# A change to a kernel

A Trainium2 kernel in Tile for eight cores. Each change is traced through the code before it is run; then its result is given, and at the end why.

## The inputs

From the reference program:

~~~python
D_MODEL = 1024
BATCH = 1
SEQ = 512
DEPTH = 2
HEAD_DIM = 64
MIX_WIDTH = D_MODEL
N_HEADS_TOTAL = MIX_WIDTH // HEAD_DIM
N_HEADS_DIFF = N_HEADS_TOTAL // 4
N_HEADS_DIL = (N_HEADS_TOTAL - N_HEADS_DIFF) // 2
N_HEADS_NA = N_HEADS_TOTAL - N_HEADS_DIFF - N_HEADS_DIL
DIFF_QK_DIM = HEAD_DIM // 2
DIL_PATTERNS = ((128, 1), (512, 4), (2048, 16))
GRID_W = 64
NA_KH = 8
NA_KW = 16
D_FF = 2816
CONV_W = 3
ROPE_THETA = 10000.0
Q_BLOCK = 128
EPS = 1e-6
NEG = -1e30
kernel_name = "hybrid_diff_dilated_neighborhood_encoder"
_drawn_inputs = setup_float32
def setup_float32(seed: int = 0) -> dict:
    key = jax.random.key(0)
    ks = jax.random.split(key, 16)
    D = D_MODEL
    def nrm(k, shape, s):
        return jax.random.normal(k, shape, jnp.float32) * s
    return {
        "x": nrm(ks[0], (BATCH, SEQ, D), 1.0),
        "c": nrm(ks[1], (BATCH, D), 1.0),
        "w_ada": nrm(ks[2], (DEPTH, D, 6 * D), 0.5 * D ** -0.5),
        "b_ada": nrm(ks[3], (DEPTH, 6 * D), 0.02),
        "g_attn": 1.0 + nrm(ks[4], (DEPTH, D), 0.02),
        "w_in": nrm(ks[5], (DEPTH, D, 3 * MIX_WIDTH), D ** -0.5),
        "diff_lambda": nrm(ks[6], (DEPTH, 4, DIFF_QK_DIM), 0.1),
        "diff_subln": 1.0 + nrm(ks[7], (DEPTH, HEAD_DIM), 0.02),
        "na_rpb": nrm(ks[8], (DEPTH, N_HEADS_NA, 2 * NA_KH - 1, 2 * NA_KW - 1), 0.1),
        "w_out": nrm(ks[9], (DEPTH, MIX_WIDTH, D), MIX_WIDTH ** -0.5),
        "g_ffn": 1.0 + nrm(ks[10], (DEPTH, D), 0.02),
        "w_up": nrm(ks[11], (DEPTH, D, 2 * D_FF), D ** -0.5),
        "conv_w": nrm(ks[12], (DEPTH, CONV_W, D_FF), CONV_W ** -0.5),
        "conv_b": nrm(ks[13], (DEPTH, D_FF), 0.02),
        "w_down": nrm(ks[14], (DEPTH, D_FF, D), D_FF ** -0.5),
        "g_final": 1.0 + nrm(ks[15], (D,), 0.02),
    }
def setup_float32(seed=0):
    import zlib
    import numpy as np
    out = dict(_drawn_inputs(seed))
    spreads = {}
    factors = {'g_attn': 8.0,
     'diff_lambda': 8.0,
     'diff_subln': 8.0,
     'na_rpb': 8.0,
     'g_ffn': 6.884,
     'conv_b': 8.0,
     'g_final': 2.849}
    for name, (base, spread) in spreads.items():
        noise = np.random.default_rng([zlib.crc32(name.encode()), seed]).standard_normal(out[name].shape)
        drawn = base * np.exp(spread * noise) if base else spread * noise
        out[name] = __import__('jax').numpy.asarray(drawn.astype(out[name].dtype))
    for name, factor in factors.items():
        out[name] = (out[name] * factor).astype(out[name].dtype)
    return out
def setup_inputs():
    return {k: jnp.asarray(v).astype(jnp.bfloat16) for k, v in setup_float32(0).items()}
~~~

## The kernel

This version passes the check below. Parts that the changes do not touch are left out, as marked.

~~~python
import math
import numpy as np
import concourse.bass as bass
from concourse import mybir
BF = mybir.dt.bfloat16
F16 = mybir.dt.float16
F32 = mybir.dt.float32
ALU = mybir.AluOpType
ACT = mybir.ActivationFunctionType
AX = mybir.AxisListType
NEG = -1e30
GROUPS = [list(range(8))]
EPS = 1e-6
FL = 1088
P_A = ((0, 240), (240, 512))
P_B = ((0, 256), (256, 512))
P_D = ((0, 240), (240, 512))
F_CUTS = (((0, 120), (120, 240)), ((240, 331), (331, 422), (422, 512)))
# ... lines 19 to 32 left out
def _tables():
# ... lines 34 to 68 left out
    st = np.clip(col - 8, 0, 48)
# ... lines 70 to 77 left out
def kernel(tc, ins, outs):
    nc = tc.nc
    pe, dve, act, pool, sp = nc.tensor, nc.vector, nc.scalar, nc.gpsimd, nc.sync
    tab_np, base_np, cm_np = _tables()
    it = nc.inline_tensor
    d_tab = it(tab_np.astype(np.float32), name="t_tab")
    d_base = it(_bf(base_np), name="t_base")
    d_cm = it(_bf(cm_np), name="t_cm")
    d_id = it(np.eye(128, dtype=np.float32), name="t_id")
    d_anti = it(_bf(np.eye(128)[::-1]), name="t_anti")
    pid = sp.partition_id()
    hiA = pid >> 2
    hiB = (pid + 2) >> 3
    import contextlib
    with contextlib.ExitStack() as st:
        wp = st.enter_context(tc.sbuf_pool(name="wts", bufs=1))
        wk = st.enter_context(tc.sbuf_pool(name="wrk", bufs=2))
        ps = st.enter_context(tc.psum_pool(name="ps", bufs=6))
        pt = st.enter_context(tc.psum_pool(name="pt", bufs=2))
        scr = [nc.dram_tensor(f"toep{l}", (2, 8, FL), BF, kind="Internal") for l in range(2)]
        def T(shape, dt, name, tag=None):
            return wp.tile(shape, dt, name=name, tag=tag or name)
        def W(shape, dt, tag, bufs=None):
# ... lines 101 to 159 stand in the diff
        pool.dma_start(out=subl[:], in_=ins["diff_subln"].rearrange("(o l) f -> o l f", o=1).to_broadcast([128, 2, 64]))
        pool.dma_start(out=vec[14:16], in_=ins["g_ffn"][:, :])
        pool.dma_start(out=vec[16:17], in_=ins["g_final"].rearrange("(a f) -> a f", a=1))
# ... lines 163 to 168 stand in the diff
        def load_rest(l):
            wout[l] = T([128, 8, 128], BF, f"wout{l}", "wout")
            wup[l] = T([128, 8, 2, 352], BF, f"wup{l}", "wup")
            wdn[l] = T([128, 3, 1024], BF, f"wdn{l}", "wdn")
            w = ins["w_out"][l]
            sp.dma_start(out=wout[l][0:64, 0:4], in_=w[0:256].rearrange("(r p) f -> p r f", p=64))
            sp.dma_start(out=wout[l][0:64, 4:8], in_=w[768:1024].rearrange("(r p) f -> p r f", p=64))
            sp.dma_start(out=wout[l][64:128, 0:8], in_=w[256:768].rearrange("(r p) f -> p r f", p=64))
            src = ins["w_up"][l].rearrange("(r p) (s e f) -> p r s e f", p=128, s=2, e=8)
            for s in range(2):
                sp.dma_start(out=wup[l][:, :, s], in_=src[:, :, s, bass.ds(pid, 1), :].rearrange("p r e f -> p r (e f)"))
            w = ins["w_down"][l]
            sp.dma_start(out=wdn[l][:, 0:2], in_=w[0:256].rearrange("(k p) f -> p k f", p=128))
            sp.dma_start(out=wdn[l][0:96, 2], in_=w[256:352])
# ... lines 183 to 188 stand in the diff
        dve.memset(ones_h[:], 1.0)
        ones_f = T([128, 128], F32, "ones_f")
        dve.memset(ones_f[:], 1.0)
        mhalf = T([128, 8], F32, "mhalf")
        dve.memset(mhalf[:], -0.5)
        cf, th = T([128, 8], F32, "cf"), T([128, 8], F32, "th")
        act.activation(th[:], c_sb[:], ACT.Tanh, scale=0.5)
        dve.tensor_scalar(cf[:], c_sb[:], 0.5, None, ALU.mult)
        cs = T([128, 2, 8], F16, "cs")
        csf = T([128, 8], F32, "csf")
        dve.scalar_tensor_tensor(csf[:], th[:], 1.0, cf[:], ALU.add, ALU.mult)
# ... lines 200 to 215 stand in the diff
            s2 = W([128, 12], F32, "ada2", 2)
            dve.tensor_copy(s2[:, 0:2 * len(chunks)], a[:, 0:2 * len(chunks)])
            for n_, i in enumerate(chunks):
                dve.scalar_tensor_tensor(mod[l][:, i:i + 1], s2[:, 2 * n_:2 * n_ + 1], vc[:, 6 * l + i:6 * l + i + 1], s2[:, 2 * n_ + 1:2 * n_ + 2], ALU.add, ALU.add)
                if i in (1, 4):
                    k = 0 if i == 1 else 1
                    dve.scalar_tensor_tensor(gsc[l][:, k:k + 1], mod[l][:, i:i + 1], 1.0, vc[:, 12 + 2 * k + l:13 + 2 * k + l], ALU.add, ALU.mult)
        def gather(dst, src, pat, stream):
            with tc.collective(replica_groups=GROUPS, shared_outs=[d[:] for d in dst], sems=len(dst), stream=stream) as cc:
                for d, s, p_, sem in zip(dst, src, pat, cc.sems):
# ... lines 226 to 246 stand in the diff
        rstd0 = T([128, 512], F32, "rstd0")
        drms0 = T([128, 4, 128], F16, "drms0")
        rp0 = mm()
        for t in range(4):
            dg_ = W([128, 128], F32, "dg32")
            dve.tensor_scalar(dg_[:], ident[:], rcol0[:, t:t + 1], None, ALU.mult)
            pe.matmul(rp0[:, 128 * t:128 * t + 128], lhsT=ones_f[:], rhs=dg_[:], start=True, stop=True)
            dve.tensor_scalar(drms0[:, t], id16[:], rms0[:, t:t + 1], None, ALU.mult)
        act.activation(rstd0[:], rp0[:], ACT.Copy)
# ... lines 256 to 263 left out
        cwc = T([128, 3, 8], F32, "cwc")
        X = T([128, 512], F32, "X")
        def small_consts():
            p = pt.tile([128, 4, 128], BF, tag="tp", name="tpv2")
# ... lines 268 to 289 left out
            p = pt.tile([128, 4, 128], BF, tag="tp", name="tpo")
# ... lines 291 to 294 left out
        def late_mods_a():
            ada(0, (2, 4, 3, 5))
            for i in (3, 4, 2, 5):
                load_ada(1, i)
        def late_mods_b():
            ada(1, (0, 1, 3, 4, 2, 5))
            shs = T([128, 3], F16, "shs")
            dve.tensor_copy(shs[:, 0:1], mod[0][:, 3:4])
            dve.tensor_copy(shs[:, 1:2], mod[1][:, 0:1])
            dve.tensor_copy(shs[:, 2:3], mod[1][:, 3:4])
            gather([shg], [shs], [AG], "s0")
        def ffn_bias(l):
            b = mm()
            for s in range(2):
                for k, (o, n) in enumerate(CHS):
                    for r in range(8):
                        pe.matmul(b[0:n, 3 * s + k:3 * s + k + 1], lhsT=wup[l][:, r, s, o:o + n], rhs=shg[:, r, 2 * l:2 * l + 1], start=r == 0, stop=r == 7)
            bgu = T([128, 6], F32, f"bgu{l}")
            nbg = T([128, 3], F32, f"nbg{l}")
            cb = T([128, 3], F32, f"cb{l}")
            cd = T([128, 9, 128], F16, f"cd{l}", "cd")
            g = T([128, 3, 514], F16, f"g{l}", "g")
            for k, (o, n) in enumerate(CHS):
                dve.tensor_copy(bgu[0:n, k:k + 1], b[0:n, k:k + 1])
                dve.tensor_copy(bgu[0:n, 3 + k:4 + k], b[0:n, 3 + k:4 + k])
                dve.tensor_scalar(nbg[0:n, k:k + 1], bgu[0:n, k:k + 1], -1.0, None, ALU.mult)
                dve.tensor_copy(g[0:n, k, 0:1], nbg[0:n, k:k + 1])
                dve.tensor_copy(g[0:n, k, 513:514], nbg[0:n, k:k + 1])
                ws = W([128, 1], F32, "wsum", 3)
# ... lines 324 to 330 stand in the diff
            for r in range(8):
                pe.matmul(b[:, 0:384], lhsT=sh(r).to_broadcast([128, 128]), rhs=win[l][:, r], start=r == 0, stop=r == 7)
            o = T([128, 384], F16, f"bqkv{l}", "bqkv")
            act.activation(o[:], b[:, 0:384], ACT.Copy)
            return o
        def rope(l, q, s0, s1, dst):
            n = s1 - s0
            dt = F32 if l == 0 else F16
            t1, t2 = W([128, 512], dt, "t1"), W([128, 512], dt, "t2")
            dve.tensor_tensor(t1[:, 0:n], q[:, s0:s1], cosr[:, s0:s1], ALU.mult)
            dve.tensor_tensor(t2[:, 0:n], q[:, s0:s1], sinr[:, s0:s1], ALU.mult)
            pe.matmul(dst[:, s0:s1], lhsT=(ident if l == 0 else id16)[:], rhs=t1[:, 0:n], start=True, stop=False)
            pe.matmul(dst[:, s0:s1], lhsT=rotT if l == 0 else rot16[:], rhs=t2[:, 0:n], start=False, stop=True)
        def vt(l, vq, rb, s0, s1):
            dve.tensor_tensor(vT[:, s0:s1], vq[:, s0:s1], rb, ALU.mult)
        def v_tiles(v):
            tp = pt.tile([128, 4, 128], F16, tag="tp", name="tpvt")
            for k in range(4):
                pe.transpose(tp[:, k], vT[:, 128 * k:128 * k + 128], id16[:])
            act.activation(v[:], tp[:], ACT.Copy)
        def attn_a(l, t, kst, qs):
            sl = slice(128 * t, 128 * t + 128)
            bo = 384 - 128 * t
            es = []
            nm = W([128, 3], F32, "nm", 4)
            sm = W([128, 3], F32, "sm", 4)
            for u in range(3):
                s = mm()
                slot = 0 if u < 2 else 1
                if u != 1:
                    pe.matmul(s[:], lhsT=anti[:], rhs=toep[l][:, slot, bo:bo + 512], start=True, stop=False)
                pe.matmul(s[:], lhsT=qs[u][:, sl], rhs=kst[slot][:], start=u == 1, stop=True)
                dve.tensor_reduce(nm[:, u:u + 1], s[:], AX.X, ALU.max, negate=True)
                e = W([128, 512], F16, "e", 7)
                act.activation(e[:], s[:], ACT.Exp, bias=nm[:, u:u + 1], accum_out=sm[:, u:u + 1])
                es.append(e)
            return es, sm
        def attn_b(l, t, st_, v, oT, off):
            es, sm = st_
            sl = slice(128 * t - off, 128 * t - off + 128)
            rc = W([128, 3], F32, "rc", 4)
            dve.reciprocal(rc[:], sm[:])
            d0, d1 = W([128, 128], F16, "d0", 3), W([128, 128], F16, "d1", 3)
            dve.tensor_scalar(d0[:], id16[:], rc[:, 0:1], None, ALU.mult)
            dve.tensor_scalar(d1[:], id16[:], rc[:, 1:2], lamn[:, l:l + 1], ALU.mult, ALU.mult)
            tb = pt.tile([128, 4, 128], F16, tag="tp", name="tpb")
# ... lines 377 to 379 left out
            dve.tensor_copy(pB[:], tb[:])
            ta = mm()
            for k in range(4):
                ks = slice(128 * k, 128 * k + 128)
                pe.matmul(ta[:, ks], lhsT=es[0][:, ks], rhs=d0[:], start=True, stop=False)
                pe.matmul(ta[:, ks], lhsT=es[1][:, ks], rhs=d1[:], start=False, stop=True)
            pA = W([128, 4, 128], F16, "pT", 4)
            act.activation(pA[:], ta[:].rearrange("p (a b) -> p a b", a=4), ACT.Copy)
            o = mm()
# ... lines 389 to 394 stand in the diff
            ss = W([128, 1], F32, "oss", 2)
            act.activation(sq[:], o[:, 0:64], ACT.Square, accum_out=ss[:])
            f1 = W([128, 1], F32, "f1", 2)
            dve.tensor_scalar(f1[:], ss[:], 1.0 / 64, EPS, ALU.mult, ALU.add)
            pool.tensor_tensor(f1[:], f1[:], mexp[:], ALU.pow)
            dve.scalar_tensor_tensor(o16[:, 0:64], o[:, 0:64], f1[:], gv[:, l], ALU.mult, ALU.mult)
            tp = pt.tile([128, 4, 128], F16, tag="tp", name="tpo2")
            pe.transpose(tp[:, 0], o16[:], id16[:])
            act.activation(oT[:, sl], tp[:, 0], ACT.Copy)
        def norm_send(l, kind, s0, s1, stream):
            n = s1 - s0
            nt = (n + 127) // 128
            nm = f"{l}{kind}{s0}"
# ... lines 408 to 443 stand in the diff
                dve.tensor_tensor(rm[:, 0:nt], ms[:, 0:nt], rc[:, 0:nt], ALU.mult)
# ... lines 445 to 452 stand in the diff
            dve.tensor_scalar(xg[:, 0:n], X[:, s0:s1], vc[:, 16:17], None, ALU.mult)
            xq = W([128, 272], BF, "xsq1")
            act.activation(xq[:, 0:n], X[:, s0:s1], ACT.Square)
            q, q2 = mm(), mm()
            fs32 = T([128, nt, 66], F32, f"fs{i}")
            fs = fs32[:].bitcast(F16)
            dve.memset(fs32[:], 0.0)
            for k, (a, b) in enumerate(cuts):
                a, b = a - s0, b - s0
                pe.transpose(q[0:b - a, 128 * k:128 * k + 128], xg[:, a:b], ident[:])
                pe.matmul(q2[0:b - a, k:k + 1], lhsT=xq[:, a:b], rhs=ones_b[:, 0:1], start=True, stop=True)
            for k, (a, b) in enumerate(cuts):
                m = b - a
                if k % 2:
                    act.activation(fs[0:m, k, 0:128], q[0:m, 128 * k:128 * k + 128], ACT.Copy)
                else:
                    dve.tensor_copy(fs[0:m, k, 0:128], q[0:m, 128 * k:128 * k + 128])
# ... lines 470 to 475 stand in the diff
            dve.tensor_reduce(ssf[:, 0:nt], fv[:, :, :, 64].rearrange("p r t -> p t r"), AX.X, ALU.add)
            dve.tensor_scalar(ssf[:, 0:nt], ssf[:, 0:nt], EPS, None, ALU.add)
            pool.tensor_tensor(rf[:, 0:nt], ssf[:, 0:nt], mhalf[:, 0:nt], ALU.pow)
            for k, (a, b) in enumerate(cuts):
                m = b - a
                ot = W([128, 8, 128], BF, "ot", 3)
                if k % 2:
                    act.activation(ot[0:m], fh[0:m, :, k, 0:128], ACT.Copy, scale=rf[0:m, k:k + 1])
                else:
                    dve.tensor_scalar(ot[0:m], fh[0:m, :, k, 0:128], rf[0:m, k:k + 1], None, ALU.mult)
                (sp, act)[k % 2].dma_start(out=outs[0][0, a:b, :], in_=ot[0:m].rearrange("p r f -> p (r f)"))
        pend = None
        vT = T([128, 512], F16, "vT")
        for l in range(2):
            v = T([128, 4, 128], F16, f"v{l}", "v")
            qs = [T([128, 512], F16, f"qs{l}{u}", f"qs{u}") for u in range(3)]
            if l == 0:
                sh0 = T([128, 8, 1], F16, "sh0")
# ... lines 494 to 562 stand in the diff
            def send_o(h):
                og[h] = T([128, 8, 256], F16, f"og{l}{h}", f"og{h}")
                gather([og[h]], [oT[h]], [AG], f"b{h}")
            def out_proj(h):
                s0, s1 = P_B[h]
                q = mm()
                for r in range(8):
# ... lines 570 to 612 stand in the diff
                    t_ = W([128, 272], F32, "tz", 3)
                    act.activation(t_[0:m, 0:nd], z[0:m, 0:nd], ACT.Tanh, bias=cb[0:m, k:k + 1])
                    zc = W([128, 272], F32, "zc", 3)
                    act.activation(zc[0:m, 0:nd], z[0:m, 0:nd], ACT.Identity, bias=cb[0:m, k:k + 1])
                    dve.scalar_tensor_tensor(t_[0:m, 0:nd], t_[0:m, 0:nd], 1.0, zc[0:m, 0:nd], ALU.add, ALU.mult)
                    dve.scalar_tensor_tensor(a[0:m, k, d0:d1], u[0:m, k, d0:d1], bgu[0:m, 3 + k:4 + k], t_[0:m, 0:nd], ALU.add, ALU.mult)
            def down(h):
                d0, d1 = P_D[h]
                nd = d1 - d0
                dp = T([128, 8, nd], F16, f"dp{l}{h}", ("wl", "wh")[h])
                for j in range(8):
                    q = mm()
                    for k, (o, m) in enumerate(CHS):
                        pe.matmul(q[:, 0:nd], lhsT=wdn[l][0:m, k, 128 * j:128 * j + 128], rhs=a[0:m, k, d0:d1], start=k == 0, stop=k == 2)
                    if j % 2:
                        act.activation(dp[:, j], q[:, 0:nd], ACT.Copy)
                    else:
                        dve.tensor_copy(dp[:, j], q[:, 0:nd])
                dg = T([128, 8, nd], F16, f"dg{l}{h}", ("dg0", "xT")[h])
                with tc.collective(replica_groups=GROUPS, shared_outs=[dg[:]], sems=1, stream=f"d{h}") as cc:
                    (sem,) = cc.sems
# ... lines 634 to 640 stand in the diff
                for r in range(8):
# ... lines 642 to 658 stand in the diff
~~~

## The check

Each version is built for the chip and then run in the instruction-level simulator with its race detector on. The run must end, and the outputs must be finite and agree with the reference within bounds. A version can fail by a data race, a semaphore race, a deadlock, NaN or inf, wrong values, a read of memory that it has not written, or a refusal by the build. The simulator fills memory that was never written with NaN and refuses most reads of bytes that still belong to an earlier tile. Tile gives a tile its slot at its first write; tiles of one tag take their slots in the order in which the code first writes them, while other ready work may be reordered; a deadlock over slots is found when the kernel is built. The race detector takes semaphore waits and drains, with what follows from them, as order. Queue order serves between TensorE's matmuls and transposes, except in the row-tile case below; on another engine it does not order a compute instruction's write after an earlier compute instruction's read, whatever the distance. It also counts as data races, when nothing orders them, two engines on one PSUM bank and 32-partition quadrant, reads included; two matmuls from different row tiles of one tiling mode into one bank and quadrant; and two Pool instructions in which different Q7 cores both read or both write the same 16 partitions, the cores being counted from each operand's start partition. A wait on an engine's compute instruction covers its earlier compute instructions. Most reads of SBUF or PSUM bytes last written under another tensor's name are refused, padding included.

## Change 1, to the kernel above

~~~diff
--- before.py
+++ after.py
@@ -101,59 +101,29 @@
             return wk.tile(shape, dt, tag=tag, name=tag, bufs=bufs)
         def mm(tag="mm"):
             return ps.tile([128, 512], F32, tag=tag, name=tag)
-        c_sb = T([128, 8], BF, "c_sb")
-        sp.dma_start(out=c_sb[:], in_=ins["c"][0, :].rearrange("(p j) -> p j", j=8))
         wada = [[None] * 6 for l in range(2)]
         def load_ada(l, i, q=sp):
             src = ins["w_ada"][l].rearrange("(p j) (s e f) -> p j s e f", j=8, s=6, e=8)
             wada[l][i] = wp.tile([128, 8, 128], BF, name=f"wada{l}{i}", tag="wada", bufs=8)
             q.dma_start(out=wada[l][i][:], in_=src[:, :, i, bass.ds(pid, 1), :].rearrange("p j e f -> p j (e f)"))
+        c_sb = T([128, 8], BF, "c_sb")
+        sp.dma_start(out=c_sb[:], in_=ins["c"][0, :].rearrange("(p j) -> p j", j=8))
+        x_n = T([128, 4, 1024], BF, "x_n", "big2")
+        def load_x(t, q):
+            q.dma_start(out=x_n[:, t], in_=ins["x"][0, t * 128:(t + 1) * 128, :])
         ident = T([128, 128], F32, "ident")
         act.dma_start(out=ident[:], in_=d_id[:, :])
+        load_x(0, act)
         vec = T([32, 128], BF, "vec")
         dve.memset(vec[:], 0.0)
         act.dma_start(out=vec[12:14], in_=ins["g_attn"][:, :])
         load_ada(0, 1)
+        load_ada(0, 0)
         sp.dma_start(out=vec[0:12], in_=ins["b_ada"].rearrange("l (s e f) -> (l s) e f", s=6, e=8)[:, bass.ds(pid, 1), :].rearrange("a e f -> a (e f)"))
-        load_ada(0, 0)
-        x_n = T([128, 4, 1024], BF, "x_n", "big2")
-        for t in range(4):
-            act.dma_start(out=x_n[:, t], in_=ins["x"][0, t * 128:(t + 1) * 128, :])
-        CHS = ((0, 128), (128, 128), (256, 96))
-        win = [T([128, 8, 384], BF, f"win{l}") for l in range(2)]
-        def load_win(l):
-            src = ins["w_in"][l].rearrange("(r p) f -> p r f", p=128)
-            qa, qb = 64 * pid, 64 * pid + 768 * hiB
-            offs = (qa + 1792 * hiA, 768 + qb, 256 + qa + 1920 * hiA, 1152 + qb, 512 + qa + 2048 * hiA, 1536 + qb)
-            for i in (2, 3, 0, 1, 4, 5):
-                o = nc.s_assert_within(offs[i], 0, 3008, skip_runtime_bounds_check_because="pid is in range(8), so every head offset lies in w_in")
-                sp.dma_start(out=win[l][:, :, 64 * i:64 * i + 64], in_=src[:, :, bass.ds(o, 64)])
-        load_win(0)
-        tabT = T([128, 1156], F32, "tabT")
-        sp.dma_start(out=tabT[:], in_=d_tab[bass.ds(pid, 1)].rearrange("e p f -> p (e f)"))
-        cosT, sinT, rotT, mskT = tabT[:, 0:512], tabT[:, 512:1024], tabT[:, 1024:1152], tabT[:, 1152:1156]
-        anti = T([128, 128], BF, "anti")
-        act.dma_start(out=anti[:], in_=d_anti[:, :])
-        cmT = T([128, 2, 896], BF, "cmT")
-        toep = [T([128, 2, 896], BF, f"toep{l}") for l in range(2)]
-        def scr_toep(l):
-            s = scr[l]
-            pool.dma_start(out=s[:, :, :], in_=d_base[:, :, :])
-            for dst, h0, n in ((s[1, 6:8], 0, 2), (s[0, 4:8], 2, 4)):
-                for h in range(n):
-                    pool.dma_start(
-                        out=dst[h:h + 1, 49:49 + 15 * 64].rearrange("h (a b) -> (h a) b", a=15)[:, 0:31],
-                        in_=ins["na_rpb"][l, h0 + h])
-        def load_toep(l):
-            for sl in range(2):
-                row = scr[l][sl, bass.ds(pid, 1), :]
-                sp.dma_start(out=toep[l][:, sl], in_=bass.AP(row.tensor, row.offset + 1, [[1, 128], [1, 896]]))
-            pool.tensor_tensor(toep[l][:], toep[l][:], cmT[:], ALU.add)
-        scr_toep(0)
-        sp.dma_start(out=cmT[:], in_=d_cm[bass.ds(pid, 1)].rearrange("e p s f -> p (e s) f"))
-        load_toep(0)
-        xo = T([128, 4, 128], BF, "xo")
-        sp.dma_start(out=xo[:], in_=ins["x"][0].rearrange("(t p) (e f) -> p t e f", p=128, e=8)[:, :, bass.ds(pid, 1), :].rearrange("p t e f -> p t (e f)"))
+        for t in (1, 2, 3):
+            load_x(t, sp)
+        for l in range(2):
+            pool.dma_start(out=scr[l][:, :, :], in_=d_base[:, :, :])
         dlam = T([128, 2, 128], BF, "dlam")
         pool.dma_start(out=dlam[:], in_=ins["diff_lambda"].rearrange("l a b -> l (a b)").rearrange("(o l) f -> o l f", o=1).to_broadcast([128, 2, 128]))
         subl = T([128, 2, 64], BF, "subl")
@@ -163,6 +133,39 @@
         cvec = T([8, 352], BF, "cvec")
         pool.dma_start(out=cvec[0:6], in_=ins["conv_w"].rearrange("l j f -> (l j) f"))
         pool.dma_start(out=cvec[6:8], in_=ins["conv_b"][:, :])
+        CHS = ((0, 128), (128, 128), (256, 96))
+        win = [T([128, 8, 384], BF, f"win{l}") for l in range(2)]
+        def load_win(l, which=(2, 3, 0, 1, 4, 5)):
+            src = ins["w_in"][l].rearrange("(r p) f -> p r f", p=128)
+            qa, qb = 64 * pid, 64 * pid + 768 * hiB
+            offs = (qa + 1792 * hiA, 768 + qb, 256 + qa + 1920 * hiA, 1152 + qb, 512 + qa + 2048 * hiA, 1536 + qb)
+            for i in which:
+                o = nc.s_assert_within(offs[i], 0, 3008, skip_runtime_bounds_check_because="pid is in range(8), so every head offset lies in w_in")
+                sp.dma_start(out=win[l][:, :, 64 * i:64 * i + 64], in_=src[:, :, bass.ds(o, 64)])
+        load_win(0, (2, 3, 0, 1))
+        tabT = T([128, 1156], F32, "tabT")
+        sp.dma_start(out=tabT[:], in_=d_tab[bass.ds(pid, 1)].rearrange("e p f -> p (e f)"))
+        cosT, sinT, rotT, mskT = tabT[:, 0:512], tabT[:, 512:1024], tabT[:, 1024:1152], tabT[:, 1152:1156]
+        load_win(0, (4, 5))
+        anti = T([128, 128], BF, "anti")
+        sp.dma_start(out=anti[:], in_=d_anti[:, :])
+        cmT = T([128, 2, 896], BF, "cmT")
+        toep = [T([128, 2, 896], BF, f"toep{l}") for l in range(2)]
+        def scr_toep(l):
+            s = scr[l]
+            for dst, h0, n in ((s[1, 6:8], 0, 2), (s[0, 4:8], 2, 4)):
+                sp.dma_start(
+                    out=dst[:, 49:49 + 15 * 64].rearrange("h (a b) -> h a b", a=15)[:, :, 0:31],
+                    in_=ins["na_rpb"][l, h0:h0 + n])
+        def load_toep(l):
+            for sl in range(2):
+                row = scr[l][sl, bass.ds(pid, 1), :]
+                sp.dma_start(out=toep[l][:, sl], in_=bass.AP(row.tensor, row.offset + 1, [[1, 128], [1, 896]]))
+        scr_toep(0)
+        sp.dma_start(out=cmT[:], in_=d_cm[bass.ds(pid, 1)].rearrange("e p s f -> p (e s) f"))
+        load_toep(0)
+        xo = T([128, 4, 128], BF, "xo")
+        sp.dma_start(out=xo[:], in_=ins["x"][0].rearrange("(t p) (e f) -> p t e f", p=128, e=8)[:, :, bass.ds(pid, 1), :].rearrange("p t e f -> p t (e f)"))
         for i in (2, 4, 3, 5):
             load_ada(0, i)
         wout, wup, wdn = [None] * 2, [None] * 2, [None] * 2
@@ -183,6 +186,7 @@
         load_rest(0)
         load_ada(1, 0)
         load_ada(1, 1)
+        st.enter_context(tc.manual_schedule(engines={mybir.EngineType.PE, mybir.EngineType.Activation, mybir.EngineType.DVE}))
         ones_b = T([128, 128], BF, "ones_b")
         dve.memset(ones_b[:], 1.0 / 1024)
         ones_h = T([128, 128], F16, "ones_h")
@@ -200,16 +204,33 @@
         dve.tensor_copy(cs[:, 0], csf[:])
         dve.tensor_tensor(cs[:, 1], csf[:], cs[:, 0], ALU.subtract)
         id16, idb = T([128, 128], F16, "id16"), T([128, 128], BF, "idb")
+        dve.tensor_copy(idb[:], ident[:])
         dve.tensor_copy(id16[:], ident[:])
-        dve.tensor_copy(idb[:], ident[:])
         vc = T([128, 32], F32, "vc")
-        p = pt.tile([128, 4, 128], BF, tag="tp", name="tpv")
-        pe.transpose(p[:, 0, 0:14], vec[0:14], idb[0:14, 0:14])
-        dve.tensor_copy(vc[:, 0:14], p[:, 0, 0:14])
+        def vec_cols():
+            p = pt.tile([128, 4, 128], BF, tag="tp", name="tpv")
+            pe.transpose(p[:, 0, 0:14], vec[0:14], idb[0:14, 0:14])
+            dve.tensor_copy(vc[:, 0:14], p[:, 0, 0:14])
+        xT = T([128, 8, 512], BF, "xT")
+        ms0, rcol0, rms0 = T([128, 4], F32, "ms0"), T([128, 4], F32, "rcol0"), T([128, 4], F32, "rms0")
+        def x_sq(t):
+            xsq = W([128, 1024], BF, "xsq", 1)
+            act.activation(xsq[:], x_n[:, t], ACT.Square, accum_out=ms0[:, t:t + 1])
+        def x_tr(t):
+            p = pt.tile([128, 8, 128], BF, tag="tp", name="tpx")
+            for r in range(8):
+                pe.transpose(p[:, r], x_n[:, t, 128 * r:128 * r + 128], idb[:])
+            if t == 3:
+                act.activation(xT[:, 0:4, 128 * t:128 * t + 128], p[:, 0:4], ACT.Copy)
+                dve.tensor_copy(xT[:, 4:8, 128 * t:128 * t + 128], p[:, 4:8])
+            else:
+                dve.tensor_copy(xT[:, :, 128 * t:128 * t + 128], p[:])
         mod = [T([128, 6], F32, f"mod{l}") for l in range(2)]
         gsc = [T([128, 2], F32, f"gsc{l}") for l in range(2)]
-        def ada(l, chunks):
+        def ada(l, chunks, before=None):
             a = mm()
+            if before:
+                before()
             for n_, i in enumerate(chunks):
                 for j in range(8):
                     pe.matmul(a[:, 2 * n_:2 * n_ + 2], lhsT=wada[l][i][:, j], rhs=cs[:, :, j], start=j == 0, stop=j == 7)
@@ -226,21 +247,19 @@
                     n = cc.remote_dma_broadcast_einops(d[:], s[:], remote_sem=sem, repeat=p_)
                     cc.wait_inc(sem, n, acquire=[d[:]])
         AG = "R p f -> S p R f"
-        ada(0, (1, 0))
+        x_tr(0)
+        x_sq(0)
+        ada(0, (1, 0), vec_cols)
         m0, m0g = T([128, 2], F32, "m0"), T([128, 8, 2], F32, "m0g")
         dve.tensor_copy(m0[:, 0:1], gsc[0][:, 0:1])
         dve.tensor_copy(m0[:, 1:2], mod[0][:, 0:1])
         gather([m0g], [m0], [AG], "s0")
-        xT = T([128, 8, 512], BF, "xT")
-        for r in range(8):
-            p = pt.tile([128, 4, 128], BF, tag="tp", name="tpx")
-            for t in range(4):
-                pe.transpose(p[:, t], x_n[:, t, 128 * r:128 * r + 128], idb[:])
-            dve.tensor_copy(xT[:, r], p[:].rearrange("p a b -> p (a b)"))
-        ms0, rcol0, rms0 = T([128, 4], F32, "ms0"), T([128, 4], F32, "rcol0"), T([128, 4], F32, "rms0")
-        for t in range(4):
-            xsq = W([128, 1024], BF, "xsq", 1)
-            act.activation(xsq[:], x_n[:, t], ACT.Square, accum_out=ms0[:, t:t + 1])
+        x_tr(1)
+        x_sq(1)
+        x_tr(2)
+        x_sq(2)
+        x_sq(3)
+        x_tr(3)
         dve.tensor_scalar(ms0[:], ms0[:], 1.0 / 1024, EPS, ALU.mult, ALU.add)
         pool.tensor_tensor(rcol0[:], ms0[:], mhalf[:, 0:4], ALU.pow)
         dve.tensor_tensor(rms0[:], ms0[:], rcol0[:], ALU.mult)
@@ -324,7 +343,7 @@
                 dve.tensor_reduce(ws[0:n], cwc[0:n, k, 3 * l:3 * l + 3], AX.X, ALU.add)
                 dve.scalar_tensor_tensor(cb[0:n, k:k + 1], ws[0:n], bgu[0:n, k:k + 1], cwc[0:n, k, 6 + l:7 + l], ALU.mult, ALU.add)
                 for j in range(3):
-                    pool.tensor_scalar(cd[0:n, 3 * k + j, :], id16[0:n], cwc[0:n, k, 3 * l + j:3 * l + j + 1], None, ALU.mult)
+                    act.activation(cd[0:n, 3 * k + j, :], id16[0:n], ACT.Copy, scale=cwc[0:n, k, 3 * l + j:3 * l + j + 1])
             return bgu, cb, cd, g
         def qkv_bias(l, sh):
             b = mm()
@@ -389,6 +408,9 @@
             for s, pT in ((1, pB), (0, pA)):
                 for k in range(4):
                     pe.matmul(o[:, 64 * s:64 * s + 64], lhsT=pT[:, k], rhs=v[:, k, 64 * s:64 * s + 64], start=k == 0, stop=k == 3)
+            return o, rc, sl, oT
+        def attn_c(l, st_):
+            o, rc, sl, oT = st_
             o16 = W([128, 128], F16, "o16", 2)
             act.activation(o16[:, 64:128], o[:, 64:128], ACT.Copy, scale=rc[:, 2:3])
             sq = W([128, 64], F32, "osq", 2)
@@ -408,36 +430,33 @@
             gi = 0 if kind == "a" else 1
             y = T([128, n], F16, "y" + nm, f"y{kind}{s0}")
             dve.tensor_scalar(y[:], X[:, s0:s1], gsc[l][:, gi:gi + 1], None, ALU.mult)
+            yg, sg = T([128, 8, n], F16, "yg" + nm, f"yg{s0}" if kind == "f" else ("og0" if s0 == 0 else "og1")), T([128, 8, nt], F32, "sg" + nm, f"sg{kind}{s0}")
+            gather([yg], [y], [AG], stream)
             sq = W([128, 272], BF, "xsq1")
             act.activation(sq[:, 0:n], X[:, s0:s1], ACT.Square)
-            q = mm()
-            s_ = T([128, nt], F32, "ss" + nm, f"ss{kind}{s0}")
-            nf = n // 128
-            if n % 128:
-                dve.memset(s_[:], 1.0)
-            for j in range(nt):
-                m = min(128, n - 128 * j)
-                pe.matmul(q[0:m, j:j + 1], lhsT=sq[:, 128 * j:128 * j + m], rhs=ones_b[:, 0:1], start=True, stop=True)
-            dve.tensor_copy(s_[:, 0:nf], q[:, 0:nf])
-            if n % 128:
-                dve.tensor_copy(s_[0:n % 128, nf:nt], q[0:n % 128, nf:nt])
-            yg, sg = T([128, 8, n], F16, "yg" + nm, f"yg{s0}" if kind == "f" else ("og0" if s0 == 0 else "og1")), T([128, 8, nt], F32, "sg" + nm, f"sg{kind}{s0}")
-            gather([yg, sg], [y, s_], [AG, AG], stream)
-            return yg, sg
-        def norm_recv(sg, n, rms):
+            def stats():
+                q = mm()
+                s_ = T([128, nt], F32, "ss" + nm, f"ss{kind}{s0}")
+                nf = n // 128
+                if n % 128:
+                    pool.memset(s_[:], 1.0)
+                for j in range(nt):
+                    m = min(128, n - 128 * j)
+                    pe.matmul(q[0:m, j:j + 1], lhsT=sq[:, 128 * j:128 * j + m], rhs=ones_b[:, 0:1], start=True, stop=True)
+                dve.tensor_copy(s_[:, 0:nf], q[:, 0:nf])
+                if n % 128:
+                    dve.tensor_copy(s_[0:n % 128, nf:nt], q[0:n % 128, nf:nt])
+                gather([sg], [s_], [AG], stream + "s")
+            return yg, sg, stats
+        def norm_cols(sg, n, rms):
             nt = (n + 127) // 128
             ms, rc = W([128, 4], F32, "msr", 3), W([128, 4], F32, "rcs", 3)
             dve.tensor_reduce(ms[:, 0:nt], sg[:].rearrange("p r t -> p t r"), AX.X, ALU.add)
             dve.tensor_scalar(ms[:, 0:nt], ms[:, 0:nt], EPS, None, ALU.add)
             pool.tensor_tensor(rc[:, 0:nt], ms[:, 0:nt], mhalf[:, 0:nt], ALU.pow)
-            b = mm()
+            dg_ = W([128, 3, 128], F16, "dg16", 2)
             for j in range(nt):
-                m = min(128, n - 128 * j)
-                dg_ = W([128, 128], F16, "dg16", 3)
-                dve.tensor_scalar(dg_[:], id16[:], rc[:, j:j + 1], None, ALU.mult)
-                pe.matmul(b[:, 128 * j:128 * j + m], lhsT=ones_h[:], rhs=dg_[:, 0:m], start=True, stop=True)
-            rb = W([128, 272], F32, "rb", 2)
-            act.activation(rb[:, 0:n], b[:, 0:n], ACT.Copy)
+                dve.tensor_scalar(dg_[:, j], id16[:], rc[:, j:j + 1], None, ALU.mult)
             dr = None
             if rms:
                 rm = W([128, 4], F32, "rmr", 3)
@@ -445,8 +464,16 @@
                 dr = W([128, 3, 128], F16, "drm", 2)
                 for j in range(nt):
                     dve.tensor_scalar(dr[:, j], id16[:], rm[:, j:j + 1], None, ALU.mult)
-            return rb, dr
-        def finish_piece(i, s0, s1, cuts, stream):
+            return dg_, dr
+        def norm_rows(dg_, n):
+            b = mm()
+            for j in range(0, n, 128):
+                m = min(128, n - j)
+                pe.matmul(b[:, j:j + m], lhsT=ones_h[:], rhs=dg_[:, j // 128, 0:m], start=True, stop=True)
+            rb = W([128, 272], F32, "rb", 2)
+            act.activation(rb[:, 0:n], b[:, 0:n], ACT.Copy)
+            return rb
+        def finish_send(i, s0, s1, cuts, stream):
             n = s1 - s0
             nt = len(cuts)
             xg = W([128, 272], F32, "xgf", 2)
@@ -470,6 +497,9 @@
                 dve.tensor_copy(fs32[0:m, k, 64:65], q2[0:m, k:k + 1])
             fg32 = T([128, 8, nt * 66], F32, f"fg{i}", ("yg0", "yg256")[i])
             gather([fg32], [fs32[:].rearrange("p a b -> p (a b)")], [AG], stream)
+            return fg32, nt, cuts
+        def finish_recv(st_):
+            fg32, nt, cuts = st_
             fv = fg32[:].rearrange("p r (t f) -> p r t f", t=nt)
             fh = fg32[:].bitcast(F16).rearrange("p r (t f) -> p r t f", t=nt)
             rf, ssf = W([128, 3], F32, "rf", 2), W([128, 3], F32, "ssf", 2)
@@ -494,69 +524,81 @@
                 dve.tensor_copy(sh0[:], m0g[:, :, 1:2])
                 wh = T([128, 8, 384], F16, "wh")
                 wl = T([128, 8, 256], F16, "wl")
-                for i in (1, 0):
+                def w_split(i):
                     cs_ = slice(128 * i, 128 * i + 128)
                     for r in range(8):
-                        dve.tensor_scalar(wh[:, r, cs_], win[0][:, r, cs_], m0g[:, r, 0:1], None, ALU.mult)
-                        dve.scalar_tensor_tensor(wl[:, r, cs_], win[0][:, r, cs_], m0g[:, r, 0:1], wh[:, r, cs_], ALU.mult, ALU.subtract)
-                for r in range(8):
-                    act.activation(wh[:, r, 256:384], win[0][:, r, 256:384], ACT.Copy, scale=m0g[:, r, 0:1])
-                bb = qkv_bias(0, lambda r: sh0[:, r])
-                pq = [None] * 3
-                for i in (1, 0, 2):
-                    q = pq[i] = mm()
+                        if r == 0 and i == 1:
+                            dve.tensor_scalar(wh[:, r, cs_], win[0][:, r, cs_], m0g[:, r, 0:1], None, ALU.mult)
+                        else:
+                            act.activation(wh[:, r, cs_], win[0][:, r, cs_], ACT.Copy, scale=m0g[:, r, 0:1])
+                        if i < 2:
+                            dve.scalar_tensor_tensor(wl[:, r, cs_], win[0][:, r, cs_], m0g[:, r, 0:1], wh[:, r, cs_], ALU.mult, ALU.subtract)
+                def proj(i):
+                    q = mm()
                     for r in range(8):
                         pe.matmul(q[:], lhsT=wh[:, r, 128 * i:128 * i + 128], rhs=xT[:, r], start=r == 0, stop=False)
                         if i < 2:
                             pe.matmul(q[:], lhsT=wl[:, r, 128 * i:128 * i + 128], rhs=xT[:, r], start=False, stop=False)
                     pe.matmul(q[:], lhsT=bb[:, 128 * i:128 * i + 128], rhs=drms0[:].rearrange("p a b -> p (a b)"), start=False, stop=True)
-                kr = mm()
-                rope(0, pq[1], 0, 512, kr)
+                    return q
                 kst = [T([128, 512], F16, f"kst{l}{s}", f"kst{s}") for s in range(2)]
-                act.activation(kst[0][0:64], kr[0:64], ACT.Copy)
-                dve.tensor_tensor(kst[0][64:128], kr[0:64], kst[0][0:64], ALU.subtract)
-                act.activation(kst[1][64:128], kr[64:128], ACT.Copy)
-                dve.tensor_tensor(kst[1][0:64], kr[64:128], kst[1][64:128], ALU.subtract)
-                qr = mm()
-                for s0, s1 in P_B:
-                    rope(0, pq[0], s0, s1, qr)
+                def q_piece(s0, s1):
+                    rope(0, qp, s0, s1, qr)
                     for u in range(3):
                         a_, b_ = (slice(0, 64), slice(64, 128)) if u < 2 else (slice(64, 128), slice(0, 64))
                         dve.tensor_scalar(qs[u][a_, s0:s1], qr[a_, s0:s1], mskT[a_, u:u + 1], None, ALU.mult)
                         act.activation(qs[u][b_, s0:s1], qr[a_, s0:s1], ACT.Copy, scale=mskT[a_, u:u + 1])
-                vt(0, pq[2], rstd0[:], 0, 512)
-                v_tiles(v)
-                small_consts()
+                w_split(1)
+                bb = qkv_bias(0, lambda r: sh0[:, r])
+                kp = proj(1)
+                w_split(0)
+                qp = proj(0)
+                dve.tensor_tensor(toep[0][:], toep[0][:], cmT[:], ALU.add)
+                kr, qr = mm(), mm()
+                rope(0, kp, 0, 512, kr)
+                w_split(2)
+                act.activation(kst[0][0:64], kr[0:64], ACT.Copy)
+                act.activation(kst[1][64:128], kr[64:128], ACT.Copy)
+                dve.tensor_tensor(kst[0][64:128], kr[0:64], kst[0][0:64], ALU.subtract)
+                dve.tensor_tensor(kst[1][0:64], kr[64:128], kst[1][64:128], ALU.subtract)
+                q_piece(*P_B[0])
+                vp = proj(2)
+                vt(0, vp, rstd0[:], 0, 512)
+                def heads_rest():
+                    v_tiles(v)
+                    q_piece(*P_B[1])
             else:
                 bb = qkv_bias(1, lambda r: shg[:, r, 1:2])
                 pq = [mm() for i in range(3)]
-                kr, qr = mm(), mm()
                 k16 = T([128, 512], F16, "k16", "kst0")
                 kst = [k16, k16]
-                for (s0, s1), (yg, sg) in zip(P_A, pend):
+                for h_, (s0, s1) in enumerate(P_A):
+                    yg, sg = pend[h_]
                     n = s1 - s0
-                    rb, dr = norm_recv(sg, n, True)
+                    dg_, dr = norm_cols(sg, n, True)
+                    for i in (1, 0, 2):
+                        for r in range(8):
+                            pe.matmul(pq[i][:, s0:s1], lhsT=win[1][:, r, 128 * i:128 * i + 128], rhs=yg[:, r], start=r == 0, stop=False)
+                    rb = norm_rows(dg_, n)
                     pool.tensor_tensor(cosr[:, s0:s1], cosT[:, s0:s1], rb[:, 0:n], ALU.mult)
                     pool.tensor_tensor(sinr[:, s0:s1], sinT[:, s0:s1], rb[:, 0:n], ALU.mult)
                     for i in (1, 0, 2):
-                        for r in range(8):
-                            pe.matmul(pq[i][:, s0:s1], lhsT=win[1][:, r, 128 * i:128 * i + 128], rhs=yg[:, r], start=r == 0, stop=False)
                         for j in range(0, n, 128):
                             m = min(128, n - j)
                             pe.matmul(pq[i][:, s0 + j:s0 + j + m], lhsT=bb[:, 128 * i:128 * i + 128], rhs=dr[:, j // 128, 0:m], start=False, stop=j + 128 >= n)
-                        if i == 1:
-                            rope(1, pq[1], s0, s1, kr)
-                            act.activation(k16[:, s0:s1], kr[:, s0:s1], ACT.Copy)
-                        elif i == 0:
-                            rope(1, pq[0], s0, s1, qr)
-                            for u in range(3):
-                                if u == 1:
-                                    act.activation(qs[u][:, s0:s1], qr[:, s0:s1], ACT.Copy, scale=mskT[:, u:u + 1])
-                                else:
-                                    dve.tensor_scalar(qs[u][:, s0:s1], qr[:, s0:s1], mskT[:, u:u + 1], None, ALU.mult)
-                        else:
-                            vt(1, pq[2], rb[:, 0:n], s0, s1)
-                v_tiles(v)
+                    kr = mm()
+                    rope(1, pq[1], s0, s1, kr)
+                    act.activation(k16[:, s0:s1], kr[:, s0:s1], ACT.Copy)
+                    qr = mm()
+                    rope(1, pq[0], s0, s1, qr)
+                    dve.tensor_scalar(qs[0][:, s0:s1], qr[:, s0:s1], mskT[:, 0:1], None, ALU.mult)
+                    act.activation(qs[1][:, s0:s1], qr[:, s0:s1], ACT.Copy, scale=mskT[:, 1:2])
+                    dve.tensor_scalar(qs[2][:, s0:s1], qr[:, s0:s1], mskT[:, 2:3], None, ALU.mult)
+                    vt(1, pq[2], rb[:, 0:n], s0, s1)
+                    if h_ == 0:
+                        absorb1()
+                def heads_rest():
+                    v_tiles(v)
             oT = [T([128, 256], F16, f"oT{l}{h}", f"oT{h}") for h in range(2)]
             og = [None, None]
             yc = [None, None]
@@ -570,43 +612,31 @@
                     pe.matmul(q[:, 0:256], lhsT=wout[l][:, r], rhs=og[h][:, r], start=r == 0, stop=r == 7)
                 dve.scalar_tensor_tensor(X[:, s0:s1], q[:, 0:256], mod[l][:, 2:3], X[:, s0:s1], ALU.mult, ALU.add)
                 yc[h] = norm_send(l, "f", s0, s1, f"c{h}")
-            s_ = attn_a(l, 0, kst, qs)
-            s1_ = attn_a(l, 1, kst, qs)
-            attn_b(l, 0, s_, v, oT[0], 0)
-            if l == 0:
-                late_mods_a()
-            s_ = attn_a(l, 2, kst, qs)
-            attn_b(l, 1, s1_, v, oT[0], 0)
-            send_o(0)
-            if l == 0:
-                late_mods_b()
-            s1_ = attn_a(l, 3, kst, qs)
-            attn_b(l, 2, s_, v, oT[1], 256)
-            bgu, cb, cd, g = ffn_bias(l)
-            attn_b(l, 3, s1_, v, oT[1], 256)
-            out_proj(0)
-            send_o(1)
-            if l == 0:
-                load_win(1)
-                scr_toep(1)
-                load_toep(1)
             u = T([128, 3, 512], F16, f"u{l}", "u")
             a = T([128, 3, 512], F16, f"a{l}", "a")
-            def up(h):
+            def up_mm(h, ks):
                 s0, s1 = P_B[h]
-                yg, sg = yc[h]
-                rb, _ = norm_recv(sg, 256, False)
-                for k, (o, m) in enumerate(CHS):
+                yg = yc[h][0]
+                qq = []
+                for k in ks:
+                    o, m = CHS[k]
                     for s in range(2):
                         q = mm()
                         for r in range(8):
                             pe.matmul(q[0:m, 0:256], lhsT=wup[l][:, r, s, o:o + m], rhs=yg[:, r], start=r == 0, stop=r == 7)
-                        dst = g[0:m, k, 1 + s0:1 + s1] if s == 0 else u[0:m, k, s0:s1]
-                        dve.tensor_tensor(dst, q[0:m, 0:256], rb[0:m, 0:256], ALU.mult)
-            def glu(h):
+                        qq.append((q, k, s))
+                return qq
+            def up_ev(h, qq, rb):
+                s0, s1 = P_B[h]
+                for q, k, s in qq:
+                    m = CHS[k][1]
+                    dst = g[0:m, k, 1 + s0:1 + s1] if s == 0 else u[0:m, k, s0:s1]
+                    dve.tensor_tensor(dst, q[0:m, 0:256], rb[0:m, 0:256], ALU.mult)
+            def glu(h, ks=(0, 1, 2)):
                 d0, d1 = P_D[h]
                 nd = d1 - d0
-                for k, (o, m) in enumerate(CHS):
+                for k in ks:
+                    o, m = CHS[k]
                     z = mm()
                     for j in range(3):
                         pe.matmul(z[0:m, 0:nd], lhsT=cd[0:m, 3 * k + j, 0:m], rhs=g[0:m, k, d0 + j:d1 + j], start=j == 0, stop=j == 2)
@@ -634,7 +664,7 @@
                     k = cc.remote_dma_broadcast_einops(dg[:], dp[:], remote_sem=sem, rearrange="R p S f -> S p R f")
                     cc.wait_inc(sem, k, acquire=[dg[:]])
                 return dg
-            def absorb(h, dg):
+            def absorb(h, dg, l=l):
                 d0, d1 = P_D[h]
                 nd = d1 - d0
                 q = mm()
@@ -642,17 +672,64 @@
                     pe.matmul(q[:, 0:nd], lhsT=id16[:], rhs=dg[:, r], start=r == 0, stop=r == 7)
                 dve.scalar_tensor_tensor(X[:, d0:d1], q[:, 0:nd], mod[l][:, 5:6], X[:, d0:d1], ALU.mult, ALU.add)
                 if l == 0:
-                    return norm_send(1, "a", d0, d1, f"a{h}")
-                finish_piece(h, d0, d1, F_CUTS[h], f"f{h}")
-            up(0)
+                    yg, sg, stats = norm_send(1, "a", d0, d1, f"a{h}")
+                    stats()
+                    return yg, sg
+                return finish_send(h, d0, d1, F_CUTS[h], f"f{h}")
+            a0 = attn_a(l, 0, kst, qs)
+            heads_rest()
+            a1 = attn_a(l, 1, kst, qs)
+            b0 = attn_b(l, 0, a0, v, oT[0], 0)
+            if l == 0:
+                small_consts()
+                late_mods_a()
+            a2 = attn_a(l, 2, kst, qs)
+            attn_c(l, b0)
+            b1 = attn_b(l, 1, a1, v, oT[0], 0)
+            a3 = attn_a(l, 3, kst, qs)
+            attn_c(l, b1)
+            send_o(0)
+            b2 = attn_b(l, 2, a2, v, oT[1], 256)
+            if l == 0:
+                late_mods_b()
+            attn_c(l, b2)
+            b3 = attn_b(l, 3, a3, v, oT[1], 256)
+            out_proj(0)
+            attn_c(l, b3)
+            send_o(1)
+            yc[0][2]()
+            bgu, cb, cd, g = ffn_bias(l)
+            if l == 0:
+                load_win(1)
+                scr_toep(1)
+                load_toep(1)
+                dve.tensor_tensor(toep[1][:], toep[1][:], cmT[:], ALU.add)
+            q0 = up_mm(0, (0,))
+            dg_, _ = norm_cols(yc[0][1], 256, False)
+            rb = norm_rows(dg_, 256)
+            up_ev(0, q0, rb)
+            q0 = up_mm(0, (1,))
             out_proj(1)
+            up_ev(0, q0, rb)
+            q0 = up_mm(0, (2,))
+            yc[1][2]()
+            up_ev(0, q0, rb)
             glu(0)
+            q0 = up_mm(1, (0,))
+            dg_, _ = norm_cols(yc[1][1], 256, False)
+            rb = norm_rows(dg_, 256)
+            up_ev(1, q0, rb)
             dg0 = down(0)
-            up(1)
+            up_ev(1, up_mm(1, (1,)), rb)
+            up_ev(1, up_mm(1, (2,)), rb)
+            glu(1)
             r0 = absorb(0, dg0)
-            glu(1)
             dg1 = down(1)
             if l == 0:
                 load_rest(1)
-            r1 = absorb(1, dg1)
-            pend = [r0, r1]
+                pend = [r0, None]
+                def absorb1(dg1=dg1, absorb=absorb):
+                    pend[1] = absorb(1, dg1)
+            else:
+                finish_recv(r0)
+                finish_recv(absorb(1, dg1))
~~~

### Trace

1. Hunks in order.
 - Loads: `c_sb`, `x_n` and `win` are reordered. `d_base` goes to both `scr[l]` from Pool early, and the `na_rpb` writes become two 3-D DMAs on SP. The `cmT` add leaves `load_toep`.
 - `tc.manual_schedule` fixes code order on PE, Activation and DVE.
 - `vec_cols`, `x_sq` and `x_tr` (tag `tp`, `[128,8,128]` BF) are new, and `ada` gains `before`.
 - `cd` is built by Activation instead of Pool.
 - `attn_b` is split, and `attn_c` holds the tail.
 - `norm_send` gathers `yg` first and `sg` later through `stats`, on stream `c0s` and similar. `norm_recv` becomes `norm_cols` plus `norm_rows`, with `dg16` `[128,3,128]`.
 - `finish_piece` is split.
 - The layer-0 projections gain `heads_rest`, and the layer-1 projections gain `absorb1`.
 - `up` is split into `up_mm` and `up_ev`. The per-layer main sequence is rewritten, and `small_consts()` moves.

2. Toeplitz scratch. `dst[:, 49:49 + 15 * 64]` viewed as `h a b` and cut to 31 columns has shape (n, 15, 31). The source `na_rpb[l, h0:h0+n]` has the same shape for n = 2 and n = 4. The heads taken are 0..1 and 2..5, and N_HEADS_NA is 6. Both sides are DRAM. The writes follow the base write in code order, and so does the read in `load_toep`. The DVE add of `cmT` on `toep[0]` precedes `attn_a(0, 0)`, and the add on `toep[1]` precedes layer 1. This closes.

3. `x_tr`. Eight 128-column BF slices take 2048 bytes, exactly one bank. At t = 3 Activation reads `p[:, 0:4]` and DVE reads `p[:, 4:8]` of that bank. The Trainium skill counts even two reads there as a collision, but Tile serialises two engines on one bank of one tensor. `idb` is copied earlier. `vec_cols` reads `vec[0:14]`, whose rows come from the memset and from DMAs issued before it. Closed.

4. Could fixed order deadlock on the six `mm` slots in layer 0? `kp`, `qp`, `kr`, `qr` and `vp` are five tiles. At `attn_a(0, 0)`, `qp` and `qr` remain live for `q_piece(*P_B[1])`, while `kp`, `kr` and `vp` have had all their readers earlier. Three score tiles make five live. With slots taken from the free ones, nothing waits on a later instruction.
 The peaks that follow are small: `o` of `b0` plus the three tiles of the next `attn_a`, or `o` of `b3` plus the `q` of `out_proj(0)`. Tag `e` has 7 buffers; a0 and a1 hold 6, and `attn_b` of t = 0 frees three before a2. Closed.

5. Layer-1 slots. Three `pq` are held, and `b`, `kr` and `qr` make six. `b` is released by the Activation copy to `rb`, which precedes `rope`. `absorb1` then needs one tile for `q` and one for `stats`, and `b` and `kr` are free by then.
 The second half's `start=True` in a `pq` bank clears bits only after the first half's last accumulation, `dr` included. Closed.

6. `absorb1`. The defaults bind `dg1` and the layer-0 `absorb`, whose own default is l = 0, so `mod[0]` and `norm_send(1, "a", 240, 512, ...)` are used. `pend[1]` is filled at the end of trip h_ = 0 and read at h_ = 1. Its `dg` sits under tag `xT` until the layer-1 `down(1)`, which is much later. Closed.

7. Deferred `stats`. `sq` under `xsq1` has two buffers. For h = 0 it is written in `out_proj(0)` and read by `yc[0][2]()`, with no other `xsq1` write between them. For h = 1 the reader follows `out_proj(1)` by one group. `sg` is gathered before `norm_cols` reads it in both cases. For n = 272, nt = 3, the Pool memset covers `s_`, and the DVE copies fill two columns and then 16 rows of the third. `s_` is SBUF, so the Pool operand is legal. Closed.

8. `small_consts()` moved. It was called after `v_tiles(v)` and before any attention. The new layer-0 order is `a0 = attn_a(...)`, `heads_rest()`, `a1 = attn_a(...)`, `b0 = attn_b(l, 0, a0, v, oT[0], 0)`, then `small_consts()`.
 Which of its results are read before that call? `vc` columns 14 and 15 are read by `late_mods_a` (chunk 4), after it. `cwc` is read by `ffn_bias` and `X` by `out_proj(0)`, both after it. `gv` and `mexp` are read in `attn_c(l, b0)`, after it.
 `attn_b`, however, has `dve.tensor_scalar(d1[:], id16[:], rc[:, 1:2], lamn[:, l:l + 1], ALU.mult, ALU.mult)`, and that comes before it.

9. Who writes `lamn`? The write is in left-out lines, so the printed structure has to place it. No printed line reads `dlam` or writes `lamn`. The left-out places inside `kernel` are lines 256 to 263, the body of `small_consts` (268 to 289 and 291 to 293), line 294 behind it, and 377 to 379 in `attn_b`. The last of these lie between `tb` and the copy to `pB`, so they should hold the transposes into `tb`.
 Lines 256 to 263 are eight lines. They have to supply `cosr` and `sinr` with their layer-0 values, since `rope(0, ...)` ran before `small_consts` even in the earlier version. They also have to declare the kernel-scope names `rot16`, `gv`, `lamn` and `mexp`.
 The lambda needs a product, a reduction, an exponential, a difference and a per-layer constant, and these hardly fit there as well. The 22 lines in `small_consts` have the room, beyond a `vc` copy and the `cwc` transposes. The placement is an inference from line counts, not a printed line.

10. Consequence if `lamn` is filled in `small_consts`. DVE is under `manual_schedule`, so `d1` of t = 0 is issued before the write to `lamn`. Even without that, dependencies follow code order: the read has no earlier writer, and the write only becomes a write after a read. The tile has no written bytes, and no slot, at the read. That is a read of memory never written, on every core and every schedule.

11. Remaining places. `act.activation(cd..., scale=cwc[...])` takes a per-partition pointer scale, which is legal. The `up_mm` and `up_ev` pairs hold two tiles at a time. `glu(0)` reads `g` up to column 241, which the first 256 columns and the left pad cover. `glu(1)` runs after all of `up_ev(1, ...)`. `finish_recv(r0)` follows its gather. No further fault appears.

12. Weighing. Everything printed closes except the moved `small_consts()`. If the lambda were finished in lines 256 to 263, the version would pass, but the line budget speaks against it. The forecast is a read of `lamn` before it is written, met in the first `attn_b`.

Verdict before the run: it reads memory that it has not written, or goes out of bounds (chance of passing: 24 in 100).

### Result

The version read memory that it had not written, or went out of bounds.

~~~text
concourse.bass_interp.WorkerFailure: Worker process crashed during simulation: 1 (exit code 1), 2 (exit code 1), 3 (exit code 1), 4 (exit code 1), 5 (exit code 1), 6 (exit code 1), 7 (exit code 1), 8 (exit code 1)
Worker 1 raised RuntimeError: Attempt to read data for sbuf tensor lamn_324 (id: 67) accessed memory that's uninitialized
(The other workers' errors are in this exception's `raised`, and on stderr.)
~~~

## Trying a fix

Steps 8 to 10 found it: `lamn_324`, named in the message, is `lamn[:, l:l + 1]`, read for `d1` in the first `attn_b`. Its write is likely in `small_consts`. Calling that between `a1` and `b0` supplies it and still leaves it after `heads_rest()`.

~~~diff
--- before.py
+++ after.py
@@ -680,7 +680,8 @@
             heads_rest()
             a1 = attn_a(l, 1, kst, qs)
+            if l == 0:
+                small_consts()
             b0 = attn_b(l, 0, a0, v, oT[0], 0)
             if l == 0:
-                small_consts()
                 late_mods_a()
             a2 = attn_a(l, 2, kst, qs)
~~~

The write to `lamn` would now precede its first reader in code order, and the other results of `small_consts` keep all their readers behind it. By then the six score tiles of `a0` and `a1` have been read, so `mm` holds nothing but `qp` and `qr` at most, and the `tp` tiles rotate. The main risk is a fault later in the rewritten sequence that the early stop hid, such as a race in the new `stats` gathers. Chance of passing: 76 in 100.

The patched version passed the check.

The pass confirms that `small_consts` writes `lamn`, which the cause guessed with "likely" from left-out lines: only that call moved. The patch cures the fault; it was not run on a chip. It gives up a small part of the change, the deferral of `small_consts` past the first `attn_b`, and keeps it behind `a0`, `heads_rest()` and `a1`.

## Why change 1 failed

The deciding rule, that unwritten memory may as a rule not be read, comes from the stated check. Tile orders by code order, so a write traced later only has to follow the read, and no wait can supply the value.

Before the change, layer 0 ran `v_tiles(v)` and `small_consts()` ahead of every attention call, and that protected the read.

A chip would likely be harmed too (not run): by the code, layer 0, block 0 would scale the second softmax map by whatever bytes were there.

The trace in hindsight. Steps 8 to 10 decided it: step 8 found the early reader, and step 10 drew the unwritten read from it. Step 9 rested on left-out lines, placing the writer in `small_consts` by counting lines.

Step 8 is false in one detail: "`vc` columns 14 and 15 are read by `late_mods_a` (chunk 4)". With `12 + 2 * k + l` and k = 1, `ada(0, ...)` reads column 14; column 15 is read by `ada(1, ...)` in `late_mods_b`. Both still come after the call, so the finding stands. Step 9's "22 lines in `small_consts`" counts 268 to 289 only; lines 291 to 293 make 25, which strengthens its argument. The runs showed no second fault.

To carry over. When a helper that fills constants is called later in the code, list every tile it may write and find the first reader of each between the old and the new call place, inside called functions too. Here `attn_b` read `lamn` in that gap.
